# A change to a kernel

A Trainium2 kernel in raw Bass. Each change is traced through the code before it is run; then its result is given, and at the end why.

## The inputs

From the reference program:

~~~python
D_MODEL = 1024
BATCH = 1
SEQ = 512
DEPTH = 1
MEM_LEN = 256
HEAD_DIM = 64
CHUNK = 128
A_GROUPS = 4
A_WIDTH = D_MODEL // 2
A_GROUP_W = A_WIDTH // A_GROUPS
SWA_HEADS = 4
SWA_KV_HEADS = 2
SWA_WIDTH = SWA_HEADS * HEAD_DIM
SWA_KV_WIDTH = SWA_KV_HEADS * HEAD_DIM
WINDOW = 128
MEM_HEADS = 4
MEM_WIDTH = MEM_HEADS * HEAD_DIM
MIX_WIDTH = A_WIDTH + SWA_WIDTH + MEM_WIDTH
IN_WIDTH = 2 * A_WIDTH + SWA_WIDTH + 2 * SWA_KV_WIDTH + MEM_WIDTH + MIX_WIDTH
N_BUCKETS = 32
MAX_DISTANCE = 128
EPS = 1e-6
NEG = -1e30
CHUNK_2 = 64
Q_BLOCK = 128
N_HEADS = 16
N_KV_HEADS = 4
ROPE_DIM = HEAD_DIM // 4
ROPE_THETA = 500000.0
IDX_HEADS = 8
IDX_DIM = 64
TOPK_MAX = 256
SSD_D_INNER = 2 * D_MODEL
SSD_HEAD_DIM = 64
SSD_HEADS = SSD_D_INNER // SSD_HEAD_DIM
SSD_GROUPS = 4
SSD_STATE = 128
SSD_CONV = 4
SSD_XBC = SSD_D_INNER + 2 * SSD_GROUPS * SSD_STATE
N_EXPERT_GROUPS = 4
EXPERTS_PER_GROUP = 8
EXPERT_TOPK = 2
EXPERT_HIDDEN = 256
Q_W = N_HEADS * HEAD_DIM
IN_PROJ_W = sum(SPLITS)
def setup_inputs(seed=0):
    out = dict(first_inputs(seed))
    for name, value in second_inputs(seed + 1).items():
        if name != "x":
            out[name + "_2"] = value
    return out
def setup_inputs(seed=0):
    import zlib
    import numpy as np
    out = dict(_drawn_inputs(seed))
    spreads = {}
    factors = {'mem_norm_g': 4.134,
     'v_norm_b': 4.674,
     'attn_sinks': 4.891,
     'attn_norm_2': 2.69,
     'q_norm_2': 8.0,
     'k_norm_2': 7.108,
     'idx_k_norm_2': 5.445,
     'conv_b_2': 2.752,
     'ssd_norm_2': 3.827,
     'ffn_norm_2': 2.819,
     'b_route_group_2': 4.547,
     'b_route_expert_2': 5.974,
     'd_skip_2': 2.997}
    for name, (base, spread) in spreads.items():
        noise = np.random.default_rng([zlib.crc32(name.encode()), seed]).standard_normal(out[name].shape)
        drawn = base * np.exp(spread * noise) if base else spread * noise
        out[name] = __import__('jax').numpy.asarray(drawn.astype(out[name].dtype))
    for name, factor in factors.items():
        out[name] = (out[name] * factor).astype(out[name].dtype)
    return out
~~~

## The kernel

This version passes the check below. Parts that the changes do not touch are left out, as marked.

~~~python
from contextlib import ExitStack, contextmanager
import numpy as np
import concourse.bass as bass
from concourse import mybir
F32 = mybir.dt.float32
F32R = mybir.dt.float32r
ALU = mybir.AluOpType
ACT = mybir.ActivationFunctionType
AX = mybir.AxisListType
P = 128
S = 512
D = 1024
TT = S // P
KC = D // P
HALF = KC // 2
EPS = 1e-6
NEG = -1e30
MEM = 256
HD = 64
A_U, A_V, SQKV, MQ, Z1 = 0, 512, 1024, 1536, 1792
Q2, KV2, IQ2, IK2, Z2, XBC2, DT2, GA2, GB2 = 0, 1024, 1536, 2048, 2120, 4168, 7240, 7272, 8296
SMALL = 104
TOPK = 128
ARENA = 198
N_EXP = 32
HID = 256
SLOTS = (2 * S - N_EXP) // P + N_EXP
ROWS_A = {"pre": 0, "mem": 8, "attn": 16, "ffn": 24, "ssd": 32, "conv_b": 48}
N_ROWS_A, N_ROWS_B = 72, 96
class Turns:
    def __init__(self, eng, full, free):
        self.eng, self.full, self.free = eng, full, free
        self.k, self.off, self.half = 0, 0, 0
    def take(self):
        s = self.k % 2
        if self.k >= 2:
            self.eng.wait_ge(self.free[s], self.half + self.k // 2)
        self.k += 1
        return s
    def settle(self):
        for s in range(2):
            self.eng.wait_ge(self.free[s], (self.k + 1 - s) // 2)
    def see(self):
        s = self.k % 2
        self.k += 1
        self.eng.wait_ge(self.full, self.off + self.k)
        return s
    def skip(self, n=1):
        self.k += n
    @contextmanager
    def loop(self, count, per):
        first = self.k
        with self.eng.Fori(0, count) as i:
            self.off, self.half = i * per, i * (per // 2)
            yield i
        assert self.k == first + per and per % 2 == 0
        self.off = self.half = 0
        self.k = first + per * count
def query_block(b):
    return TT - 1 - b // 4
# ... lines 61 to 78 left out
def bc(ap, axis, n):
    a = ap.unsqueeze(axis)
    shape = list(a.shape)
    shape[axis] = n
    return a.broadcast_to(shape)
def matmul3(pe, out, x, w, first, last):
    pe.matmul(out, x[0], w[0], start=first, stop=False)
    pe.matmul(out, x[1], w[0], start=False, stop=False)
    return pe.matmul(out, x[0], w[1], start=False, stop=last)
def slot_steps(eng, step):
    rounds = (SLOTS - 1) // 3
    step(0, 0)
    with eng.Fori(0, rounds) as i:
        for j in (1, 2, 3):
            step(3 * i + j, j % 3)
    for s in range(3 * rounds + 1, SLOTS):
        step(s, s % 3)
def program(nc, d, out):
    w1, w2 = d["w_in"][0], d["w_in_2"][0]
    x1_dram = nc.dram_tensor("x1_scratch", [S, D], F32, kind="Internal").ap()
    bias_dram = nc.dram_tensor("bias_scratch", [4, 384], F32, kind="Internal").ap()
    rows_dram = nc.dram_tensor("rows_scratch", [S, D], F32, kind="Internal").ap()
    y_dram = nc.dram_tensor("y_scratch", [SLOTS * P, D], F32, kind="Internal").ap()
    mT_dram = nc.dram_tensor("merged_scratch", [P, KC, S], F32, kind="Internal").ap()
    gates_dram = [nc.dram_tensor(f"gate_scratch{i}", [P, 4, 512], F32, kind="Internal").ap() for i in range(4)]
    e_gate, e_up, e_down = (d[n][0].rearrange("g e k n -> (g e) k n") for n in ("w_gate_2", "w_up_2", "w_down_2"))
    with ExitStack() as ctx:
        def sb(name, shape, dt=F32):
            return ctx.enter_context(nc.sbuf_tensor(name, shape, dt))
        def sem(name):
            return ctx.enter_context(nc.semaphore(name))
# ... lines 110 to 121 left out
        st = sb("st", [P, 10, 64])
        top = sb("top", [P, 2, 8])
        sm = sb("sm", [P, 6, 4, 4])
        ps = [ctx.enter_context(nc.psum_tensor(f"ps{i}", [P, 4, 512], F32)) for i in range(2)]
# ... lines 126 to 128 left out
        def at(name, kib, shape, dt=F32):
            size = int(np.prod(shape[1:])) * 4
            assert kib * 1024 + size <= ARENA * 1024, name
            return nc.alloc_sbuf_tensor_at(name, shape, dt, offset=base + int(kib * 1024))
# ... lines 133 to 139 left out
        vtmp = at("vtmp", 16, [P, TT, 512])
        yT = at("yT", 32, [P, KC, S])
        relb, bucket = at("relb", 32, [32, 4]), at("bucket", 33, [32, 384])
        outside, brow = at("outside", 35, [4, 384]), at("brow", 37, [4, 384])
        rows_a, rows_b = at("rows_a", 40, [N_ROWS_A, P]), at("rows_b", 41, [N_ROWS_B, P])
        uT, vt = at("uT", 48, [P, 4, S]), at("vt", 56, [P, TT, 512])
        zT = at("zT", 64, [P, KC, S])
        memb = at("memb", 64, [P, 2, D])
        qT1, mqT = at("qT1", 80, [P, 2, S]), at("mqT", 84, [P, 2, S])
        kT1, sv1 = at("kT1", 88, [P, S]), at("sv1", 90, [P, TT, P])
        mkT, mv = at("mkT", 92, [P, 2, MEM]), at("mv", 94, [P, 2, MEM])
        v_g, v_b, b_s = at("v_g", 96, [P, 512]), at("v_b", 98, [P, 512]), at("b_s", 100, [P, 4, P])
        post_g = at("post_g", 102, [P, D])
        wsp, wspT = at("wsp", 106, [P, 4, P]), at("wspT", 108, [P, 4, P])
        bias, bias_r = at("bias", 106, [P, 4, 256]), at("bias_r", 110, [P, 4, 256])
        yt1 = at("yt1", 114, [P, 2, 256])
        junk1 = at("junk1", 116, [P, 512])
        sg = at("sg", 0, [P, KC, S])
        qt = at("qt", 16, [P, TT, 1024])
        yah = at("yah", 16, [P, KC, S], F32R)
        iqt, iqT = at("iqt", 32, [P, TT, 512]), at("iqT", 40, [P, 4, S])
        yal = at("yal", 32, [P, KC, S], F32R)
        kvt, kT2 = at("kvt", 48, [P, TT, 512]), at("kT2", 56, [P, 2, S])
        qT2, sel = at("qT2", 60, [P, 8, S]), at("sel", 76, [P, TT, S])
        yt2, rot = at("yt2", 84, [P, 2, 256]), at("rot", 86, [P, 2, TT, 128])
        ikt = at("ikt", 90, [P, TT, P])
        pT2, pr2 = at("pT2", 92, [P, 4, 512]), at("pr2", 100, [P, 2, 4, 512])
        dtt = at("dtt", 0, [P, 8, TT, 32])
        sqr, rel = at("sqr", 92, [P, TT, 512]), at("rel", 100, [P, 4, 512])
        score, ikT = at("score", 108, [P, 3, 512]), at("ikT", 114, [P, S])
        smt = at("smt", 116, [P, TT, SMALL])
        mT = at("mT", 100, [P, KC, S])
# ... lines 172 to 206 left out
        def gain(name, k):
            return cols[:, ROWS_A[name] + k:ROWS_A[name] + k + 1]
# ... lines 209 to 214 left out
        cols_ready, setup_done = sem("cols_ready"), sem("setup_done")
        ss_ready, rms_ready, rows_ready = sem("ss_ready"), sem("rms_ready"), sem("rows_ready")
        hi_ready, lo_ready = sem("hi_ready"), sem("lo_ready")
        brow_ready, bias_out, bias_in = sem("brow_ready"), sem("bias_out"), sem("bias_in")
        wspT_ready, u_ready, v_ready, v_normed = sem("wspT_ready"), sem("u_ready"), sem("v_ready"), sem("v_normed")
        qkv1_ready, mkv_ready, z1_ready = sem("qkv1_ready"), sem("mkv_ready"), sem("z1_ready")
        max_ready, exp_ready, sink_ready = sem("max_ready"), sem("exp_ready"), sem("sink_ready")
        s_full, s_free, t_full, v_full, yt_full = (sem(n) for n in ("s_full", "s_free", "t_full", "v_full", "yt_full"))
        pT_ready, yt_ready, yT_ready = sem("pT_ready"), sem("yt_ready"), sem("yT_ready")
        wo_ready, x1_ready, x1_saved, x1_back = sem("wo_ready"), sem("x1_ready"), sem("x1_saved"), sem("x1_back")
        iq_ready, small_ready, kv_ready, q_ready = sem("iq_ready"), sem("small_ready"), sem("kv_ready"), sem("q_ready")
        iq_rows, k_rows, q_rows = sem("iq_rows"), sem("k_rows"), sem("q_rows")
        iqT_ready, kT_ready, qT_ready, rel_ready = sem("iqT_ready"), sem("kT_ready"), sem("qT_ready"), sem("rel_ready")
        sq_q_ready, sq_q_used = sem("sq_q_ready"), sem("sq_q_used")
        sq_ready, rel_used, sel_ready, sga_ready = sem("sq_ready"), sem("rel_used"), sem("sel_ready"), sem("sga_ready")
        conv_in, conv_out, xs_ready, xtok_ready = sem("conv_in"), sem("conv_out"), sem("xs_ready"), sem("xtok_ready")
        dt_step, dt_act = sem("dt_step"), sem("dt_act")
        acs_ready, e_ready, m_ready = sem("acs_ready"), sem("e_ready"), sem("m_ready")
        xd_ready, xe_ready, st_ready = sem("xd_ready"), sem("xe_ready"), sem("st_ready")
        mT_saved, mT_back, ssd_done, sgb_back = sem("mT_saved"), sem("mT_back"), sem("ssd_done"), sem("sgb_back")
# ... lines 235 to 247 left out
        JOBS = 38
        JOB_MQ, JOB_SMALL, JOB_Z = 4, 10, 26
        PARAMS = 0
# ... lines 251 to 275 left out
        PARAMS = 16 * len(params)
# ... lines 277 to 279 left out
            def tile(parts):
                n = tiles[0]
                if n >= 2:
                    sp.wait_ge(w_split, n - 1)
                for dst, src in parts(stage[:, n % 2]):
                    sp.dma_start(dst, src).then_inc(w_in_sem[n % 2], 16)
                tiles[0] += 1
            def halves(w, r0, c0, ncols=512):
                for h in range(2):
                    src = w[r0 + 512 * h:r0 + 512 * (h + 1), c0:c0 + ncols].rearrange("(k p) n -> p k n", p=P)
                    tile(lambda t, src=src: [(t[:, a:a + 2, 0:ncols], src[:, a:a + 2, :]) for a in (0, 2)])
# ... lines 291 to 347 left out
            def gate_up(e, b):
                for c, w in ((0, e_gate), (1, e_up)):
                    sp.dma_start(w_gu[b][:, c], w[bass.ds(e, 1)].rearrange("e (p k) n -> p (e k) n", p=P)).then_inc(gu_in[b], 16)
            def down(e, b):
                sp.dma_start(w_dn[b][:], e_down[bass.ds(e, 1)].rearrange("e (f p) n -> p (e f) n", p=P)).then_inc(dn_in[b], 16)
            def expert(s):
                return nc.sync.value_load(slot_e[0:1, bass.ds(s, 1)], min_val=0, max_val=N_EXP - 1)
            def store(s, b):
                sp.dma_start(y_dram[bass.ds(s * P, P), :], yg[b][:]).then_inc(y_out[b], 16)
# ... lines 357 to 383 left out
            def split(b, n):
                hi_, lo_, whole = w_hi[:, b, :, 0:n], w_lo[:, b, :, 0:n], stage[:, b, :, 0:n]
                nc.gpsimd.tensor_tensor(hi_, whole, unit[:].unsqueeze(1).broadcast_to([P, HALF, n]), ALU.mult)
                pool.drain()
                nc.gpsimd.tensor_tensor(lo_, whole, hi_.bitcast(F32), ALU.subtract).then_inc(w_split, 1)
            def split_job(i, n=512):
                for b in range(2):
                    pool.wait_ge(w_in_sem[b], 32 * i + 32)
                    pool.wait_ge(w_used, 2 * i + (b - 1))
                    split(b, n)
# ... lines 394 to 425 left out
        def _(pe):
            turns = Turns(pe, turn_full, turn_free)
            tile = [0, 0]
            def parts(t, *ix):
                return t[0][ix], t[1][ix]
            x_parts, w_parts, ya_parts = (hi, lo), (w_hi, w_lo), (yah, yal)
            everything = slice(None)
            def weights():
                b = tile[0] % 2
                pe.wait_ge(w_split, tile[1] + tile[0] + 1)
                tile[0] += 1
                return b
            def features(x=x_parts, chunks=4, n=S, more=None, ready=None):
                s = turns.take()
                for half in range(2):
                    if ready:
                        pe.wait_ge(lo_ready, ready - 1 + half)
                    b = weights()
                    for m in range(chunks):
                        for k in range(HALF):
                            w = parts(w_parts, everything, b, k)
                            w = tuple(a[:, P * m:P * (m + 1)] for a in w)
                            last = matmul3(pe, ps[s][:, m, 0:n], w, parts(x, everything, HALF * half + k, slice(0, n)),
                                           half == 0 and k == 0, half == 1 and k == HALF - 1)
                    if more:
                        last = more(s, b, half)
                    last.then_inc(w_used, 1)
                pe.drain().then_inc(turn_full, 1)
# ... lines 454 to 467 left out
            def turn_rows(rows, tiles=TT, chunks=KC):
                for c0 in range(0, chunks, 4):
                    s = turns.take()
                    for c in range(4):
                        for t in range(tiles):
                            last = pe.transpose(ps[s][:, c, P * t:P * (t + 1)], rows(t, c0 + c), ident[:])
                    last.then_inc(turn_full, 1)
# ... lines 475 to 484 left out
            def mem_values(s, b, half):
                for t in range(2):
                    for k in range(HALF):
                        last = matmul3(pe, ps[s][:, 2 + t, 0:MEM],
                                       parts(x_parts, everything, HALF * half + k, slice(P * t, P * (t + 1))),
                                       parts(w_parts, everything, b, k, slice(256, 512)),
                                       half == 0 and k == 0, half == 1 and k == HALF - 1)
                return last
# ... lines 493 to 495 left out
            def swa_values(s, b, half):
                for t in range(TT):
                    for k in range(HALF):
                        last = matmul3(pe, ps[s][:, 3, P * t:P * (t + 1)],
                                       parts(x_parts, everything, HALF * half + k, slice(P * t, P * (t + 1))),
                                       parts(w_parts, everything, b, k, slice(384, 512)),
                                       half == 0 and k == 0 and t == 0, half == 1 and k == HALF - 1 and t == TT - 1)
                return last
# ... lines 504 to 557 left out
                        for c in range(2):
                            last = pe.transpose(p_yt[:, P * c:P * (c + 1)], yt[:, b % 2, P * c:P * (c + 1)], ident[:])
                        last.then_inc(yt_full, 1)
                pe.wait_ge(s_free, base + batches)
                yt_free(batches)
            def scores1(b, s):
                n = b % 4
                for h in range(4):
                    if b < 4:
                        lanes = slice(HD * (h // 2), HD * (h // 2 + 1))
                        q, k = qT1[lanes, h % 2, P * n:P * (n + 1)], kT1[lanes, P * max(n - 1, 0):P * (n + 1)]
                    else:
                        lanes = slice(HD * (h % 2), HD * (h % 2 + 1))
                        q, k = mqT[lanes, h // 2, P * n:P * (n + 1)], mkT[lanes, h // 2, :]
                    last = pe.matmul(s[:, h, 0:k.shape[1]], q, k, start=True, stop=True)
                return last
            def values1(b, h, kb):
                if b < 4:
                    return sv1[:, max(b - 1, 0) + kb, HD * (h // 2):HD * (h // 2 + 1)]
                return mv[:, kb, HD * h:HD * (h + 1)]
            pe.wait_ge(qkv1_ready, 2)
            pe.wait_ge(mkv_ready, 1)
            attention(8, scores1, values1, lambda b: 1 if b == 0 else 2, lambda b: pr1[:, b % 2], lambda b: pT1, yt1, 0,
# ... lines 581 to 609 left out
            for c in range(2):
                for t in range(TT):
                    last = pe.transpose(ps[s][:, c, P * t:P * (t + 1)], kvt[:, t, P * c:P * (c + 1)], ident[:])
            last.then_inc(turn_full, 1)
            features()
            features()
            pe.wait_ge(q_rows, 1)
            turn_rows(lambda t, c: qt[:, t, P * c:P * (c + 1)])
            features()
            def scores2(b, s):
                n, g = query_block(b), b % 4
                lanes = slice(HD * (g % 2), HD * (g % 2 + 1))
                for i in range(4):
                    last = pe.matmul(s[:, i, 0:P * (n + 1)], qT2[lanes, 4 * (g // 2) + i, P * n:P * (n + 1)],
                                     kT2[lanes, g // 2, 0:P * (n + 1)], start=True, stop=True)
                return last
            pe.wait_ge(kT_ready, 1)
            pe.wait_ge(qT_ready, 2)
            attention(16, scores2, lambda b, h, kb: kvt[:, kb, 256 + HD * (b % 4):256 + HD * (b % 4 + 1)],
                      lambda b: query_block(b) + 1, lambda b: pr2[:, b % 2], lambda b: pT2, yt2, 8,
                      lambda b: pe.wait_ge(yal_ready, b) if b else pe.wait_ge(yT_ready, 8))
            pe.wait_ge(yal_ready, 16)
            features(ya_parts)
            features(ya_parts)
            def turn_back(n):
                pe.wait_ge(xs_ready, n)
                s = turns.take()
                src = bT if n == 1 else xsT
                for t in range(TT):
                    for c in range(4):
                        last = pe.transpose(ps[s][:, t, P * c:P * (c + 1)], src[:, c, P * t:P * (t + 1)], ident[:])
                last.then_inc(turn_full, 1)
# ... lines 642 to 718 left out
            def turn_slot(s, b, first=False):
                for k in range(KC):
                    last = pe.transpose(p_rows[:, k // 4, P * (k % 4):P * (k % 4 + 1)], xg[b][:, k:D:KC], ident[:])
                last.then_inc(turned, 1)
            def project(b):
                for k in range(KC):
                    last = pe.matmul(p_gu, xT[:, k, :], w_gu[b][:, :, k, :], start=(k == 0), stop=(k == KC - 1))
                last.then_inc(gu_done, 1)
            def down(s, b):
                pe.wait_ge(actT_ready, s + 1)
                for c in range(2):
                    for f in range(2):
                        last = pe.matmul(p_dn[:, c, :], actT[:, f, :], w_dn[b][:, f, 512 * c:512 * (c + 1)], start=(f == 0), stop=(f == 1))
                last.then_inc(dn_done, 1)
# ... lines 733 to 766 left out
        def _(act_eng):
            A = act_eng
# ... lines 769 to 771 left out
            def norm(rows, n, junk, k):
                for t in range(n):
                    A.activation(junk, rows(t), ACT.Square, accum_out=st[:, 0, k + t:k + t + 1])
                    A.drain()
                A.drain()
                A.activation(st[:, 1, k:k + n], st[:, 0, k:k + n], ACT.Sqrt, scale=1.0 / D, bias=st[:, 9, 0:1]).then_inc(rms_ready, 1)
            def high_parts(name, first=0, n=S, chunks=KC):
                for c0 in range(0, chunks, 4):
                    s = turns.see()
                    for c in range(4):
                        A.activation(hi[:, c0 + c, 0:n], ps[s][:, c, 0:n], ACT.Copy, scale=gain(name, first + c0 + c))\
                            .then_inc(hi_ready, 1)
            def softmax(b, base, width, src, dst, sinks_too):
                k = b % 4
                A.wait_ge(max_ready, base + b + 1)
                for h in range(4):
                    last = A.activation(dst[:, h, 0:width], src[:, h, 0:width], ACT.Exp, bias=sm[:, 2, k, h:h + 1],
                                        accum_out=sm[:, 1, k, h:h + 1])
                if sinks_too:
                    last = A.activation(sm[:, 4, k, :], sm[:, 3, k, :], ACT.Exp)
                last.then_inc(exp_ready, 1)
            A.wait_ge(setup_done, 1)
            A.wait_ge(mem_in, 16)
            norm(lambda t: memb[:, t, :], 2, yT[:, 6:8, :].rearrange("p c n -> p (c n)"), 0)
            A.wait_ge(cols_ready, 1)
            turns.skip()
            high_parts("mem", n=MEM)
            A.wait_ge(x_in, 16)
            norm(lambda t: xres[:, t, :], TT, yT[:, 6:8, :].rearrange("p c n -> p (c n)"), 4)
            s = turns.see()
            A.activation(mkT[:], ps[s][:, 0:2, 0:MEM], ACT.Copy)
            A.activation(mv[:], ps[s][:, 2:4, 0:MEM], ACT.Copy).then_inc(mkv_ready, 1)
            A.drain().then_inc(turn_free[s], 1)
            high_parts("pre")
            s = turns.see()
            for h in range(4):
                A.activation(qT1[HD * (h // 2):HD * (h // 2 + 1), h % 2, :], ps[s][HD * (h % 2):HD * (h % 2 + 1), h // 2, :],
                             ACT.Copy, scale=HD ** -0.5)
            A.activation(kT1[:], ps[s][:, 2, :], ACT.Copy)
            A.activation(sv1[:], ps[s][:, 3, :].rearrange("p (t n) -> p t n", t=TT), ACT.Copy).then_inc(qkv1_ready, 1)
            A.drain().then_inc(turn_free[s], 1)
            s = turns.see()
            A.activation(vt[:], ps[s][:], ACT.Gelu_apprx_tanh).then_inc(v_ready, 1)
            A.drain().then_inc(turn_free[s], 1)
            A.wait_ge(v_ready, 2)
            A.activation(st[:, 4, 0:16], st[:, 3, 0:16], ACT.Sqrt, scale=1.0 / P, bias=st[:, 9, 0:1]).then_inc(rms_ready, 1)
            s = turns.see()
            A.activation(uT[:], ps[s][:], ACT.Gelu_apprx_tanh).then_inc(u_ready, 1)
            A.drain().then_inc(turn_free[s], 1)
            s = turns.see()
            A.activation(mqT[:], ps[s][:, 0:2, :], ACT.Copy, scale=HD ** -0.5).then_inc(qkv1_ready, 1)
            A.drain().then_inc(turn_free[s], 1)
            for c in range(2):
# ... lines 825 to 829 left out
            def turned_probabilities(b, base, width, dst):
                for half in range(2):
                    A.wait_ge(t_full, 2 * (base + b) + half + 1)
                    A.activation(dst[:, 2 * half:2 * half + 2, 0:width], p_t[:, :, 0:width], ACT.Copy).then_inc(pT_ready, 1)
            for i in range(8 + 3):
                if i < 4:
# ... lines 836 to 842 left out
                if b >= 0:
                    A.wait_ge(yt_full, b + 1)
                    c0, n = (4, b) if b < 4 else (6, b - 4)
                    A.activation(yT[:, c0:c0 + 2, P * n:P * (n + 1)],
                                 p_yt[:, 0:256].rearrange("p (c t) -> p c t", c=2), ACT.Copy).then_inc(yT_ready, 1)
            for c0 in (0, 4):
                A.wait_ge(z1_ready, 3 + c0 // 4)
                A.activation(hi[:, c0:c0 + 4, :], yT[:, c0:c0 + 4, :], ACT.Copy).then_inc(hi_ready, 4)
            for c in range(2):
                s = turns.see()
                A.activation(xn[:, :, 512 * c:512 * (c + 1)], ps[s][:], ACT.Copy).then_inc(wo_ready, 1)
                A.drain().then_inc(turn_free[s], 1)
            norm(lambda t: xn[:, t, :], TT, yT[:, 0:2, :].rearrange("p c n -> p (c n)"), 8)
# ... lines 856 to 858 left out
            s = turns.see()
            A.activation(iqt[:], ps[s][:], ACT.Copy).then_inc(iq_ready, 1)
            A.drain().then_inc(turn_free[s], 1)
            s = turns.see()
            A.activation(smt[:], ps[s][:, :, 0:SMALL], ACT.Copy).then_inc(small_ready, 1)
            A.drain().then_inc(turn_free[s], 1)
            A.wait_ge(sq_ready, 1)
            A.activation(st[:, 4, 16:20], st[:, 3, 16:20], ACT.Sqrt, scale=1.0 / HD, bias=st[:, 9, 0:1]).then_inc(rms_ready, 1)
            s = turns.see()
            A.activation(kvt[:], ps[s][:], ACT.Copy).then_inc(kv_ready, 1)
            A.drain().then_inc(turn_free[s], 1)
            s = turns.see()
            A.activation(iqT[:], ps[s][:], ACT.Copy, scale=HD ** -0.5).then_inc(iqT_ready, 1)
            A.drain().then_inc(turn_free[s], 1)
            s = turns.see()
            A.activation(ikT[:], ps[s][:, 0, :], ACT.Copy).then_inc(iqT_ready, 1)
            A.drain().then_inc(turn_free[s], 1)
            A.wait_ge(sq_ready, 2)
            A.activation(st[:, 4, 20:36], st[:, 3, 20:36], ACT.Sqrt, scale=1.0 / HD, bias=st[:, 9, 0:1]).then_inc(rms_ready, 1)
            for i in range(6):
                s = turns.see()
# ... lines 880 to 883 left out
                A.drain().then_inc(turn_free[s], 1)
                if i in (1, 3):
                    s = turns.see()
                    A.activation(qt[:, :, 256 * (i - 1):256 * (i - 1) + 512], ps[s][:], ACT.Copy).then_inc(q_ready, 1)
                    if i == 3:
                        A.wait_ge(sq_q_used, 1)
                    A.activation(sqr[:], ps[s][:], ACT.Square).then_inc(sq_q_ready, 1)
                    A.drain().then_inc(turn_free[s], 1)
            s = turns.see()
            A.activation(kT2[:], ps[s][:, 0:2, :], ACT.Copy).then_inc(kT_ready, 1)
            A.drain().then_inc(turn_free[s], 1)
            A.wait_ge(x1_saved, 16)
            def gate_a(c):
                s = turns.see()
                A.activation(sg[:, 4 * c:4 * c + 4, :], ps[s][:], ACT.Tanh, scale=0.5).then_inc(sga_ready, 1)
                A.drain().then_inc(turn_free[s], 1)
            gate_a(0)
            s = turns.see()
            A.activation(gate_early[:], ps[s][:], ACT.Tanh, scale=0.5)
            A.drain().then_inc(turn_free[s], 1)
            A.dma_start(gates_dram[0], gate_early[:]).then_inc(gate_saved[0], 16)
            A.wait_ge(sq_ready, 3)
            A.activation(st[:, 7, 0:64], st[:, 6, 0:64], ACT.Sqrt, scale=1.0 / HD, bias=st[:, 9, 0:1]).then_inc(rms_ready, 1)
            A.wait_ge(gate_saved[0], 16)
            for c in range(2):
                s = turns.see()
                for j in range(2):
                    for odd in range(2):
                        last = A.activation(qT2[HD * j:HD * (j + 1), 4 * c + odd:4 * c + odd + 3:2, :],
                                            ps[s][HD * odd:HD * (odd + 1), 2 * j:2 * j + 2, :], ACT.Copy, scale=HD ** -0.5)
                last.then_inc(qT_ready, 1)
                A.drain().then_inc(turn_free[s], 1)
            gate_a(1)
            for i in range(16 + 3):
# ... lines 918 to 922 left out
                if b >= 0:
                    A.wait_ge(yt_full, 8 + b + 1)
                    n, g = query_block(b), b % 4
                    A.activation(yah[:, 2 * g:2 * g + 2, P * n:P * (n + 1)],
                                 p_yt[:, 0:256].rearrange("p (c t) -> p c t", c=2), ACT.Copy).then_inc(yT_ready, 1)
            turns.skip(2)
            A.wait_ge(dt_step, 1)
            A.activation(dtt[:, 1], dtt[:, 0], ACT.Abs)
            A.activation(dtt[:, 6, 0, :], a_log[:], ACT.Exp)
            A.drain()
            A.activation(dtt[:, 2], dtt[:, 1], ACT.Exp, scale=-1.0).then_inc(dt_act, 1)
            A.wait_ge(dt_step, 2)
            A.activation(dtt[:, 5], dtt[:, 3], ACT.Ln).then_inc(dt_act, 1)
            def into_conv(n):
                s = turns.see()
                if n > 1:
                    A.wait_ge(conv_out, n - 1)
                A.activation(cpad[:, :, 3:3 + S], ps[s][:], ACT.Copy).then_inc(conv_in, 1)
                A.drain().then_inc(turn_free[s], 1)
            def out_of_conv(n, dst):
                A.wait_ge(conv_out, n)
                A.activation(dst[:], dst[:], ACT.Silu).then_inc(xs_ready, 1)
            def rows_back(dst):
                s = turns.see()
                A.activation(dst, ps[s][:], ACT.Copy).then_inc(xtok_ready, 1)
                A.drain().then_inc(turn_free[s], 1)
            A.wait_ge(conv_in, 1)
# ... lines 950 to 956 left out
            def z_half(i):
                s = turns.see()
                place = gate_out[(i + 2) % 4]
                if i >= 2:
                    A.wait_ge(gate_saved[1], 16)
                A.activation(place[:], ps[s][:, :, 0:256], ACT.Silu)
                A.drain().then_inc(turn_free[s], 1)
                A.dma_start(gates_dram[2 + i // 2][:, :, 256 * (i % 2):256 * (i % 2 + 1)], place[:]).then_inc(gate_saved[2 + i], 16)
# ... lines 965 to 976 left out
            for c in range(TT):
# ... lines 978 to 982 left out
                for half in range(2):
# ... lines 984 to 989 left out
                    for g in (2 * half, 2 * half + 1):
                        e = decay[:, 8 * g:8 * g + 8, :]
                        A.activation(e, e, ACT.Exp, scale=-1.0).then_inc(e_ready, 1)
                z_half(c)
                turns.skip(1 + (c > 0) + (c < TT - 1))
            def squares(g):
                A.wait_ge(gated, g + 1)
                for t in range(TT):
                    A.activation(junk3[:], xtok[:, t, 512 * g:512 * (g + 1)], ACT.Square,
                                 accum_out=st[:, 0, 32 + 4 * g + t:33 + 4 * g + t])
                    A.drain()
            def roots(r):
                k = 32 + 8 * r
                A.activation(st[:, 1, k:k + 8], st[:, 0, k:k + 8], ACT.Sqrt, scale=1.0 / 512, bias=st[:, 9, 0:1]).then_inc(rms_ready, 1)
            squares(0)
            squares(1)
# ... lines 1006 to 1017 left out
            for c0 in (0, 4):
                A.wait_ge(mT_ready, 1 + c0 // 4)
                if c0 == 0:
                    A.wait_ge(w_used, 2 * JOBS - 5)
                A.activation(hi[:, c0:c0 + 4, :], mT[:, c0:c0 + 4, :], ACT.Copy, scale=0.5).then_inc(hi_ready, 4)
            turns.skip(2)
            A.wait_ge(x2_ready, 1)
            norm(lambda t: xres[:, t, :], TT, junk4[:], 16)
            s = turns.see()
            for c in range(4):
                A.activation(hT[:, c, :], ps[s][:, c, :], ACT.Copy, scale=gain("ffn", c)).then_inc(hi_ready, 1)
            A.drain().then_inc(turn_free[s], 1)
            turns.skip(4)
# ... lines 1031 to 1034 left out
            def evacuate(s, b, stored):
                A.wait_ge(dn_done, s + 1)
                if stored is not None:
                    A.wait_ge(y_out[b], 16 * stored)
                A.activation(yg[b][:].rearrange("p (c n) -> p c n", c=2), ps[1][:, 0:2, :], ACT.Copy).then_inc(y_ready, 1)
            def step(s, b, stored, first=False):
                A.wait_ge(gu_done, s + 1)
                if not first:
                    A.wait_ge(act_ready, s)
                A.activation(sa[:], ps[0][:, 0, 0:HID], ACT.Silu).then_inc(sa_ready, 1)
                if not first:
                    evacuate(s - 1, (b - 1) % 3, stored)
                A.wait_ge(act_turned, s + 1)
                A.activation(actT[:].rearrange("p f n -> p (f n)"), ps[0][:, 1, 0:2 * P], ACT.Copy).then_inc(actT_ready, 1)
            step(0, 0, None, first=True)
            for s in (1, 2, 3):
# ... lines 1051 to 1058 left out
        def _(V):
            turns = Turns(V, turn_full, turn_free)
            his = [0]
            def unit_rows(dst, rows, n, count, k):
                V.wait_ge(rms_ready, count)
                V.reciprocal(st[:, 2, k:k + n], st[:, 1, k:k + n])
                V.drain()
                for t in range(n):
                    last = V.tensor_scalar(dst(t), rows(t), st[:, 2, k + t:k + t + 1], None, ALU.mult)
                return last
            def low_parts(name, first=0, n=S, chunks=KC):
                for c0 in range(0, chunks, 4):
                    s = turns.see()
                    for c in range(4):
                        his[0] += 1
                        V.wait_ge(hi_ready, his[0])
                        last = V.scalar_tensor_tensor(lo[:, c0 + c, 0:n], ps[s][:, c, 0:n], gain(name, first + c0 + c),
                                                      hi[:, c0 + c, 0:n].bitcast(F32), ALU.mult, ALU.subtract)
                    last.then_inc(lo_ready, 1)
                    V.drain().then_inc(turn_free[s], 1)
            def rope(x, heads):
                a, b = x[:, :, :, 0:8], x[:, :, :, 8:16]
                c, s = bc(cos[:], 2, heads), bc(sin[:], 2, heads)
                a_s, b_s_ = (rot[:, i, :, 0:8 * heads].rearrange("p t (h f) -> p t h f", h=heads) for i in range(2))
                V.tensor_tensor(a_s, a, s, ALU.mult)
                V.tensor_tensor(b_s_, b, s, ALU.mult)
                V.drain()
                V.tensor_tensor(a, a, c, ALU.mult)
                V.tensor_tensor(b, b, c, ALU.mult)
                V.drain()
                V.tensor_tensor(a, a, b_s_, ALU.subtract)
                return V.tensor_tensor(b, b, a_s, ALU.add)
            V.memset(st[:, 9, :], EPS).then_inc(setup_done, 1)
            V.memset(ones[:], 1.0)
            V.wait_ge(par_in, PARAMS)
            s = turns.see()
            V.tensor_copy(cols[:], ps[s][:, 0, 0:N_ROWS_A + N_ROWS_B]).then_inc(cols_ready, 1)
            V.tensor_tensor(brow[:], ps[s][0:4, 1, 0:384], outside[:], ALU.add).then_inc(brow_ready, 1)
            V.tensor_tensor(wspT[:], ps[s][:, 2, :].rearrange("p (g t) -> p g t", g=4), bc(tri[:], 1, 4), ALU.mult)\
                .then_inc(wspT_ready, 1)
            V.drain().then_inc(turn_free[s], 1)
            unit_rows(lambda t: xn[:, t, :], lambda t: memb[:, t, :], 2, 1, 0).then_inc(rows_ready, 1)
            V.drain()
            low_parts("mem", n=MEM)
            unit_rows(lambda t: xn[:, t, :], lambda t: xres[:, t, :], TT, 2, 4).then_inc(rows_ready, 1)
            turns.skip()
            low_parts("pre")
            turns.skip()
            turns.skip()
            V.wait_ge(v_ready, 1)
            v4 = vt[:].rearrange("p t (g c) -> p (t g) c", g=4)
            t4 = vtmp[:].rearrange("p t (g c) -> p (t g) c", g=4)
            V.tensor_reduce(st[:, 3, 0:16], v4, AX.X, ALU.add)
            V.drain()
            V.tensor_scalar(st[:, 5, 0:16], st[:, 3, 0:16], 1.0 / P, None, ALU.mult)
            V.drain()
            V.tensor_tensor(v4, v4, bc(st[:, 5, 0:16], 2, P), ALU.subtract)
# ... lines 1116 to 1118 left out
            V.tensor_reduce(st[:, 3, 0:16], t4, AX.X, ALU.add).then_inc(v_ready, 1)
            V.wait_ge(rms_ready, 3)
            V.reciprocal(st[:, 5, 0:16], st[:, 4, 0:16])
            V.drain()
# ... lines 1123 to 1185 left out
            turns.skip(2)
            V.wait_ge(rms_ready, 4)
            V.reciprocal(st[:, 2, 8:8 + TT], st[:, 1, 8:8 + TT])
            V.drain()
# ... lines 1190 to 1204 left out
            V.drain()
            V.tensor_reduce(st[:, 3, 16:20], ikt[:, :, 0:HD], AX.X, ALU.add).then_inc(sq_ready, 1)
            V.wait_ge(rms_ready, 6)
            V.reciprocal(st[:, 5, 16:20], st[:, 4, 16:20])
            V.drain()
# ... lines 1210 to 1216 left out
            def norm_heads(x, heads, gains, root):
                t = x.shape[1]
                x3 = x.rearrange("p t (h d) -> p t h d", h=heads)
                V.tensor_tensor(x3, x3, bc(root, 3, HD), ALU.mult)
                V.drain()
                return V.tensor_tensor(x3, x3, gains[:].unsqueeze(1).unsqueeze(1).broadcast_to([P, t, heads, HD]), ALU.mult)
# ... lines 1223 to 1227 left out
            V.drain()
            V.tensor_reduce(st[:, 3, 20:36], sq_k.rearrange("p t (h d) -> p t h d", h=4), AX.X, ALU.add).then_inc(sq_ready, 1)
            V.wait_ge(rms_ready, 7)
            V.reciprocal(st[:, 5, 20:36], st[:, 4, 20:36])
            V.drain()
# ... lines 1233 to 1239 left out
            for n in range(1, TT):
                w = P * (n + 1)
                row = score[:, n - 1, 0:w]
                for h4 in range(2):
                    turns.skip()
                    V.wait_ge(rel_ready, 2 * n - 1 + h4)
                    for h in range(4):
                        k = 4 * h4 + h
                        iw = smt[:, n, HD + k:HD + k + 1]
                        if k == 0:
                            last = V.tensor_scalar(row, rel[:, h, 0:w], iw, None, ALU.mult)
                        else:
                            last = V.scalar_tensor_tensor(row, rel[:, h, 0:w], iw, row, ALU.mult, ALU.add)
                        if h == 3:
                            last.then_inc(rel_used, 1)
                        V.drain()
                if n < TT - 1:
                    turns.skip()
                V.memset(score[0:64, n - 1, P * n + 64:w], -1e38)
                V.drain()
                for r in range(TOPK // 8):
                    V.max(top[:, r % 2, :], row)
                    V.drain()
                    V.match_replace(row, top[:, r % 2, :], row, -3e38)
                    V.drain()
                V.tensor_scalar(sel[:, n, 0:w], row, -2e38, NEG, ALU.is_gt, ALU.mult)
                if n > 1:
                    c = n - 2
                    V.wait_ge(sq_q_ready, c + 1)
                    V.tensor_reduce(st[:, 6, 0:64].rearrange("p (t h) -> p t h", t=TT)[:, :, 8 * c:8 * c + 8],
                                    sqr[:].rearrange("p t (h d) -> p t h d", h=8), AX.X, ALU.add).then_inc(sq_q_used, 1)
            turns.skip(3)
            V.drain().then_inc(sq_ready, 1)
            V.wait_ge(q_ready, 2)
            V.wait_ge(rms_ready, 8)
            V.reciprocal(st[:, 8, 0:64], st[:, 7, 0:64])
            V.drain()
            norm_heads(qt[:], 16, q_g, st[:, 8, 0:64].rearrange("p (t h) -> p t h", t=TT))
            V.drain()
            rope(qt[:].rearrange("p t (h d) -> p t h d", h=16), 16).then_inc(q_rows, 1)
            turns.skip(3)
            for i in range(16 + 3):
                if i < 16:
# ... lines 1283 to 1285 left out
                    for h in range(4):
                        V.tensor_tensor_reduce(pr2[:, i % 2, h, 0:width], p_s[:, h, 0:width], sel[:, n, 0:width],
                                               1.0, -3e38, ALU.add, ALU.max, sm[:, 0, k, h:h + 1])
                    V.drain().then_inc(s_free, 1)
                    V.tensor_scalar(sm[:, 2, k, :], sm[:, 0, k, :], -1.0, None, ALU.mult).then_inc(max_ready, 1)
# ... lines 1291 to 1333 left out
                def tap(k, c):
                    j = N_ROWS_A + 24 * k + c0 + c
                    return cols[:, j:j + 1]
# ... lines 1337 to 1391 left out
            def gate_group(g):
                yg = xtok[:, :, 512 * g:512 * (g + 1)]
                V.tensor_tensor(yg, yg, sz[g][:], ALU.mult).then_inc(gated, 1)
            def unit_groups(r):
                k = 32 + 8 * r
                V.wait_ge(rms_ready, 9 + r)
                V.reciprocal(st[:, 2, k:k + 8], st[:, 1, k:k + 8])
                V.drain()
                for g in (2 * r, 2 * r + 1):
                    for t in range(TT):
                        yg = xtok[:, t, 512 * g:512 * (g + 1)]
                        last = V.tensor_scalar(yg, yg, st[:, 2, 32 + 4 * g + t:33 + 4 * g + t], None, ALU.mult)
                last.then_inc(y_rows, 1)
# ... lines 1405 to 1449 left out
            def first_max(hot, x, m, key, n):
                V.tensor_tensor(hot, x, bc(m, 2, n), ALU.is_equal)
                V.drain()
                V.tensor_tensor(hot, hot, bc(order[:, 0:n], 1, TT), ALU.mult)
                V.drain()
                V.tensor_reduce(key, hot, AX.X, ALU.max)
                V.drain()
                V.tensor_tensor(hot, hot, bc(key, 2, n), ALU.is_equal)
                V.drain()
# ... lines 1459 to 1548 left out
            def rows_slot(s):
                V.wait_ge(turned, s + 1)
                V.tensor_tensor(xT[:], ps[0][:, 2:4, :].rearrange("p c (k t) -> p (c k) t", t=P), bc(ffn_kp[:], 2, P), ALU.mult)\
                    .then_inc(xT_ready, 1)
            def step(s, b, last=False):
                if not last:
                    rows_slot(s + 1)
                V.wait_ge(sa_ready, s + 1)
                if not (isinstance(s, int) and s == 0):
                    V.wait_ge(act_turned, s)
                V.tensor_tensor(act[:], sa[:], ps[0][:, 0, HID:2 * HID], ALU.mult).then_inc(act_ready, 1)
# ... lines 1560 to 1573 left out
def kernel(**inputs):
    import concourse.bacc as bacc
    from concourse.bass_utils import run_bass_kernel_spmd
    nc = bacc.Bacc("TRN2", target_bir_lowering=False, num_devices=1)
    arrays = {n: np.ascontiguousarray(a) for n, a in inputs.items()}
    arrays.update(consts())
    d = {n: nc.dram_tensor(n, a.shape, mybir.dt.from_np(a.dtype), kind="ExternalInput").ap() for n, a in arrays.items()}
    out = nc.dram_tensor("out", [1, S, D], F32, kind="ExternalOutput").ap()
    program(nc, d, out)
    return run_bass_kernel_spmd(nc, [arrays], core_ids=[0]).results[0]["out"]
~~~

## The check

Each version is built for the chip and then run in the instruction-level simulator with its race detector on. The run must end, and the outputs must be finite and agree with the reference within bounds. A version can fail by a data race, a semaphore race, a deadlock, NaN or inf, wrong values, a read of memory that it has not written, or a refusal by the build. The simulator fills memory that was never written with NaN and refuses most reads of bytes that still belong to an earlier tile.

## Change 1, to the kernel above

~~~diff
--- before.py
+++ after.py
@@ -146,20 +146,20 @@
         zT = at("zT", 64, [P, KC, S])
         memb = at("memb", 64, [P, 2, D])
         qT1, mqT = at("qT1", 80, [P, 2, S]), at("mqT", 84, [P, 2, S])
-        kT1, sv1 = at("kT1", 88, [P, S]), at("sv1", 90, [P, TT, P])
-        mkT, mv = at("mkT", 92, [P, 2, MEM]), at("mv", 94, [P, 2, MEM])
+        kT1, sv1 = [at("kT1_lower", 88, [P, S]), at("kT1_upper", 28, [P, S])], at("sv1", 90, [P, TT, P])
+        mkT, mv = [at("mkT_lower", 92, [P, 2, MEM]), at("mkT_upper", 116, [P, 2, MEM])], at("mv", 94, [P, 2, MEM])
         v_g, v_b, b_s = at("v_g", 96, [P, 512]), at("v_b", 98, [P, 512]), at("b_s", 100, [P, 4, P])
         post_g = at("post_g", 102, [P, D])
         wsp, wspT = at("wsp", 106, [P, 4, P]), at("wspT", 108, [P, 4, P])
         bias, bias_r = at("bias", 106, [P, 4, 256]), at("bias_r", 110, [P, 4, 256])
         yt1 = at("yt1", 114, [P, 2, 256])
-        junk1 = at("junk1", 116, [P, 512])
         sg = at("sg", 0, [P, KC, S])
         qt = at("qt", 16, [P, TT, 1024])
         yah = at("yah", 16, [P, KC, S], F32R)
         iqt, iqT = at("iqt", 32, [P, TT, 512]), at("iqT", 40, [P, 4, S])
         yal = at("yal", 32, [P, KC, S], F32R)
-        kvt, kT2 = at("kvt", 48, [P, TT, 512]), at("kT2", 56, [P, 2, S])
+        kvt = at("kvt", 48, [P, TT, 512])
+        kT2 = [[at(f"kT2_{half}{c}", k, [P, S]) for c, k in enumerate(ks)] for half, ks in (("lower", (56, 58)), ("upper", (114, 90)))]
         qT2, sel = at("qT2", 60, [P, 8, S]), at("sel", 76, [P, TT, S])
         yt2, rot = at("yt2", 84, [P, 2, 256]), at("rot", 86, [P, 2, TT, 128])
         ikt = at("ikt", 90, [P, TT, P])
@@ -222,6 +222,7 @@
         s_full, s_free, t_full, v_full, yt_full = (sem(n) for n in ("s_full", "s_free", "t_full", "v_full", "yt_full"))
         pT_ready, yt_ready, yT_ready = sem("pT_ready"), sem("yt_ready"), sem("yT_ready")
         wo_ready, x1_ready, x1_saved, x1_back = sem("wo_ready"), sem("x1_ready"), sem("x1_saved"), sem("x1_back")
+        zeros_ready = sem("zeros_ready")
         iq_ready, small_ready, kv_ready, q_ready = sem("iq_ready"), sem("small_ready"), sem("kv_ready"), sem("q_ready")
         iq_rows, k_rows, q_rows = sem("iq_rows"), sem("k_rows"), sem("q_rows")
         iqT_ready, kT_ready, qT_ready, rel_ready = sem("iqT_ready"), sem("kT_ready"), sem("qT_ready"), sem("rel_ready")
@@ -564,11 +565,9 @@
                 n = b % 4
                 for h in range(4):
                     if b < 4:
-                        lanes = slice(HD * (h // 2), HD * (h // 2 + 1))
-                        q, k = qT1[lanes, h % 2, P * n:P * (n + 1)], kT1[lanes, P * max(n - 1, 0):P * (n + 1)]
+                        q, k = qT1[:, h % 2, P * n:P * (n + 1)], kT1[h // 2][:, P * max(n - 1, 0):P * (n + 1)]
                     else:
-                        lanes = slice(HD * (h % 2), HD * (h % 2 + 1))
-                        q, k = mqT[lanes, h // 2, P * n:P * (n + 1)], mkT[lanes, h // 2, :]
+                        q, k = mqT[:, h // 2, P * n:P * (n + 1)], mkT[h % 2][:, h // 2, :]
                     last = pe.matmul(s[:, h, 0:k.shape[1]], q, k, start=True, stop=True)
                 return last
             def values1(b, h, kb):
@@ -618,10 +617,9 @@
             features()
             def scores2(b, s):
                 n, g = query_block(b), b % 4
-                lanes = slice(HD * (g % 2), HD * (g % 2 + 1))
                 for i in range(4):
-                    last = pe.matmul(s[:, i, 0:P * (n + 1)], qT2[lanes, 4 * (g // 2) + i, P * n:P * (n + 1)],
-                                     kT2[lanes, g // 2, 0:P * (n + 1)], start=True, stop=True)
+                    last = pe.matmul(s[:, i, 0:P * (n + 1)], qT2[:, 4 * (g // 2) + i, P * n:P * (n + 1)],
+                                     kT2[g % 2][g // 2][:, 0:P * (n + 1)], start=True, stop=True)
                 return last
             pe.wait_ge(kT_ready, 1)
             pe.wait_ge(qT_ready, 2)
@@ -799,7 +797,9 @@
             A.wait_ge(x_in, 16)
             norm(lambda t: xres[:, t, :], TT, yT[:, 6:8, :].rearrange("p c n -> p (c n)"), 4)
             s = turns.see()
-            A.activation(mkT[:], ps[s][:, 0:2, 0:MEM], ACT.Copy)
+            for j in range(2):
+                lanes = slice(HD * j, HD * (j + 1))
+                A.activation(mkT[j][lanes], ps[s][lanes, 0:2, 0:MEM], ACT.Copy)
             A.activation(mv[:], ps[s][:, 2:4, 0:MEM], ACT.Copy).then_inc(mkv_ready, 1)
             A.drain().then_inc(turn_free[s], 1)
             high_parts("pre")
@@ -807,7 +807,9 @@
             for h in range(4):
                 A.activation(qT1[HD * (h // 2):HD * (h // 2 + 1), h % 2, :], ps[s][HD * (h % 2):HD * (h % 2 + 1), h // 2, :],
                              ACT.Copy, scale=HD ** -0.5)
-            A.activation(kT1[:], ps[s][:, 2, :], ACT.Copy)
+            for j in range(2):
+                lanes = slice(HD * j, HD * (j + 1))
+                A.activation(kT1[j][lanes], ps[s][lanes, 2, :], ACT.Copy)
             A.activation(sv1[:], ps[s][:, 3, :].rearrange("p (t n) -> p t n", t=TT), ACT.Copy).then_inc(qkv1_ready, 1)
             A.drain().then_inc(turn_free[s], 1)
             s = turns.see()
@@ -890,7 +892,12 @@
                     A.activation(sqr[:], ps[s][:], ACT.Square).then_inc(sq_q_ready, 1)
                     A.drain().then_inc(turn_free[s], 1)
             s = turns.see()
-            A.activation(kT2[:], ps[s][:, 0:2, :], ACT.Copy).then_inc(kT_ready, 1)
+            A.wait_ge(zeros_ready, 1)
+            for j in range(2):
+                lanes = slice(HD * j, HD * (j + 1))
+                for c in range(2):
+                    last = A.activation(kT2[j][c][lanes], ps[s][lanes, c, :], ACT.Copy)
+            last.then_inc(kT_ready, 1)
             A.drain().then_inc(turn_free[s], 1)
             A.wait_ge(x1_saved, 16)
             def gate_a(c):
@@ -898,12 +905,12 @@
                 A.activation(sg[:, 4 * c:4 * c + 4, :], ps[s][:], ACT.Tanh, scale=0.5).then_inc(sga_ready, 1)
                 A.drain().then_inc(turn_free[s], 1)
             gate_a(0)
+            A.wait_ge(sq_ready, 3)
+            A.activation(st[:, 7, 0:64], st[:, 6, 0:64], ACT.Sqrt, scale=1.0 / HD, bias=st[:, 9, 0:1]).then_inc(rms_ready, 1)
             s = turns.see()
             A.activation(gate_early[:], ps[s][:], ACT.Tanh, scale=0.5)
             A.drain().then_inc(turn_free[s], 1)
             A.dma_start(gates_dram[0], gate_early[:]).then_inc(gate_saved[0], 16)
-            A.wait_ge(sq_ready, 3)
-            A.activation(st[:, 7, 0:64], st[:, 6, 0:64], ACT.Sqrt, scale=1.0 / HD, bias=st[:, 9, 0:1]).then_inc(rms_ready, 1)
             A.wait_ge(gate_saved[0], 16)
             for c in range(2):
                 s = turns.see()
@@ -1090,6 +1097,9 @@
                 return V.tensor_tensor(b, b, a_s, ALU.add)
             V.memset(st[:, 9, :], EPS).then_inc(setup_done, 1)
             V.memset(ones[:], 1.0)
+            V.memset(kT1[0][HD:P], 0.0)
+            V.memset(mkT[0][HD:P], 0.0)
+            V.memset(mkT[1][0:HD], 0.0)
             V.wait_ge(par_in, PARAMS)
             s = turns.see()
             V.tensor_copy(cols[:], ps[s][:, 0, 0:N_ROWS_A + N_ROWS_B]).then_inc(cols_ready, 1)
@@ -1103,6 +1113,7 @@
             unit_rows(lambda t: xn[:, t, :], lambda t: xres[:, t, :], TT, 2, 4).then_inc(rows_ready, 1)
             turns.skip()
             low_parts("pre")
+            V.memset(kT1[1][0:HD], 0.0)
             turns.skip()
             turns.skip()
             V.wait_ge(v_ready, 1)
@@ -1255,6 +1266,11 @@
                         V.drain()
                 if n < TT - 1:
                     turns.skip()
+                if n == TT - 1:
+                    V.memset(kT2[0][0][HD:P], 0.0)
+                    V.memset(kT2[0][1][HD:P], 0.0)
+                    V.memset(kT2[1][1][0:HD], 0.0)
+                    V.memset(kT2[1][0][0:HD], 0.0).then_inc(zeros_ready, 1)
                 V.memset(score[0:64, n - 1, P * n + 64:w], -1e38)
                 V.drain()
                 for r in range(TOPK // 8):
~~~

### Trace

1. Hunks, in order.
- Layout: `kT1` becomes 88 (lower) and 28 (upper) KiB, 2 KiB each. `mkT` becomes 92 and 116. `junk1` goes. `kT2` becomes four [P,512] tiles of 2 KiB: lower at 56 and 58, upper at 114 and 90.
- New semaphore `zeros_ready`.
- `scores1` and `scores2` contract over 128 partitions, picking a half by index.
- ACT fills only its own 64 lanes of `mkT`, `kT1` and `kT2`. The `kT2` fill first waits `zeros_ready` 1.
- ACT moves the `sq_ready` 3 wait and Sqrt ahead of `gate_early`.
- V adds memsets: three at the start, one after `low_parts("pre")`, four at n == 3 of the selection loop, the last with `zeros_ready`.

2. Are the zero halves the right ones? `qT1[:, h % 2]` holds head h on partitions 64*(h//2), and `kT1[h // 2]` holds data on those lanes. For h = 0 the data is on 0:64 and `V.memset(kT1[0][HD:P], 0.0)` zeroes 64:128. For h = 2 the data is on 64:128 and `kT1[1][0:HD]` is zeroed. For the memory heads `mkT[h % 2]` matches `mqT` lanes 64*(h%2), with `mkT[0][HD:P]` and `mkT[1][0:HD]` zeroed. `kT2`: lower tiles zero HD:P, upper tiles zero 0:HD, all four covered. The products equal the former 64-row contractions as long as the zeros stay.

3. Are the operands legal? Memsets are fp32 to SBUF at start partition 0 or 64, and the ACT copies read and write the same lanes. Matmul operands are [128, 128] against [128, up to 512], so an output head fits one 2 KiB bank. Nothing is refused here.

4. Is the memset of `kT1[1][0:HD]` ordered before the PE read? V issues it after `low_parts("pre")`. Later V runs a `tensor_reduce`, a drain, and eventually the reduce with `.then_inc(v_ready, 1)`. ACT has `A.wait_ge(v_ready, 2)` before the copy to `mqT` that gives the second `qkv1_ready`, and PE has `pe.wait_ge(qkv1_ready, 2)` before attention. The drain completes the memset before the increment, so the chain holds. The earlier three memsets sit before the same chain.

5. What else lives at 28 and 116 KiB in the first phase? `vtmp` is 16 to 24, so 28 to 30 is clear of it. `yT` begins at 32. `yt1` is 114 to 116, `bias_r` 110 to 114. `smt` at 116 is written only after attention 1. The places of `xn`, `pr1` and `pT1` are among left-out lines, so 28 KiB is not settled by the printed code; the late memset suggests that bytes there are busy until `low_parts("pre")`.

6. Could the `zeros_ready` wait deadlock? ACT reaches it after its six `rel` turns (i = 0..5). V reaches n == 3 after `rel_ready` 6 and, for n = 2, `sq_q_ready` 1. ACT gives that at i = 1, and at i = 3 waits `sq_q_used` 1, which V gives at n = 2. The memsets at n == 3 need nothing beyond these. The moved `sq_ready` 3 wait needs `sq_q_ready` 2, given at i = 3. No cycle shows; the relu lines are left out.

7. Do the four memsets hit live bytes? `kT2_upper0` covers `ikT` (114 to 116). The last `ikT` score matmuls precede the `rel` that V awaited at n == 3. `kT2_upper1` covers `ikt` (90 to 92), already transposed into `ikT`. `score` is 108 + 6 = 114, so its end only touches the boundary. `rot` is 86 to 90. Nothing live is lost at that moment.

8. Who writes those bytes between the memset and the last read in attention 2? `pT2` [P,4,512] is 8 KiB, 92 to 100. `pr2` is `at("pr2", 100, [P, 2, 4, 512])`: 2*4*512*4 = 16384 bytes, 16 KiB, 100 to 116. Slot 1 starts at 108, and its head 3 at 108 + 6 = 114. So `pr2[:, 1, 3, :]` is 114 to 116 KiB, exactly `kT2[1][0]`.

9. Is that tile still needed when slot 1 is written? `kT2[g % 2][g // 2]` with g = 1 is `kT2[1][0]`, read at b = 1, 5, 9, 13.
- b = 0: n = 3, V writes `pr2[:, 0]`, no overlap.
- b = 1: n = 3, width 512. PE reads `kT2[1][0]` intact. Then V runs `V.tensor_tensor_reduce(pr2[:, i % 2, h, 0:width], ...)` with i = 1, h = 3, covering all 512 columns on 128 partitions, and ACT exponentiates in `pr2[:, b % 2]`.
- b = 3: slot 1, width 512, writes the same bytes again.
- b = 5: g = 1, n = 2. PE multiplies `qT2[:, 1 + ...]`, in fact `4 * (1 // 2) + i` = i, by `kT2[1][0][:, 0:384]`, which now holds probabilities or masked scores of another batch, with no zeros left in 0:64.
- b = 9 and 13: the same, with widths 256 and 128.
The copy into `kT2` happens once, before attention, so nothing restores the keys.

10. Race or wrong values? The reads at b = 1 precede V's writes through the score semaphore. V's write for b = 3 ends with `V.drain().then_inc(s_free, 1)`, and one score area serves all batches, so scores of b = 5 follow it if PE waits `s_free` there. ACT's exponentials for b = 3 are ordered if PE transposes b = 3 before scoring b = 5; the staging of ACT's loop suggests a lag of one, but the `attention` lines are partly left out. A reported race is therefore possible, not shown.

11. Size of the damage and finiteness: heads of group 1 for query blocks 2, 1 and 0 take scores from unrelated data. Masked entries lie near -1e30, and an exponential turns them to 0, so the tile holds values in [0, 1] once exponentiated and results stay finite. Correction on the masks: blocks 128 columns wide also use `sel` for n = 0, unaffected.

12. Forecast: the pipeline of zeros and waits closes, but `pr2` slot 1 head 3 lands on `kT2[1][0]` on every schedule. Finite wrong values in three quarters of one key group's queries come first; a race over ACT's writes is the lesser possibility.

Verdict before the run: it gives wrong values (chance of passing: 4 in 100).

### Result

The version read memory that it had not written, or went out of bounds.

~~~text
RuntimeError: Attempt to read data for sbuf tensor kT2_upper0_96 (id: 77) accessed memory that's potentially conflicting with
  - pr2_104 (line 132, 
~~~

## Trying a fix

Steps 8 and 9 already found it: `kT2_upper0` starts at 114 KiB, which is head 3 of slot 1 of the 16 KiB `pr2` at 100, the two tensors that the message names; the message is cut after "line 132,". A repair has to supply 2 KiB that no tile of attention 2 writes. The bytes of `rot` serve once the last rope uses the dead `score` bytes.

~~~diff
--- before.py
+++ after.py
@@ -160,5 +160,5 @@
         yal = at("yal", 32, [P, KC, S], F32R)
         kvt = at("kvt", 48, [P, TT, 512])
-        kT2 = [[at(f"kT2_{half}{c}", k, [P, S]) for c, k in enumerate(ks)] for half, ks in (("lower", (56, 58)), ("upper", (114, 90)))]
+        kT2 = [[at(f"kT2_{half}{c}", k, [P, S]) for c, k in enumerate(ks)] for half, ks in (("lower", (56, 58)), ("upper", (86, 90)))]
         qT2, sel = at("qT2", 60, [P, 8, S]), at("sel", 76, [P, TT, S])
         yt2, rot = at("yt2", 84, [P, 2, 256]), at("rot", 86, [P, 2, TT, 128])
@@ -168,4 +168,5 @@
         sqr, rel = at("sqr", 92, [P, TT, 512]), at("rel", 100, [P, 4, 512])
         score, ikT = at("score", 108, [P, 3, 512]), at("ikT", 114, [P, S])
+        rot_q = at("rot_q", 108, [P, 2, TT, 128])
         smt = at("smt", 116, [P, TT, SMALL])
         mT = at("mT", 100, [P, KC, S])
@@ -1084,8 +1085,8 @@
                     last.then_inc(lo_ready, 1)
                     V.drain().then_inc(turn_free[s], 1)
-            def rope(x, heads):
+            def rope(x, heads, scratch=rot):
                 a, b = x[:, :, :, 0:8], x[:, :, :, 8:16]
                 c, s = bc(cos[:], 2, heads), bc(sin[:], 2, heads)
-                a_s, b_s_ = (rot[:, i, :, 0:8 * heads].rearrange("p t (h f) -> p t h f", h=heads) for i in range(2))
+                a_s, b_s_ = (scratch[:, i, :, 0:8 * heads].rearrange("p t (h f) -> p t h f", h=heads) for i in range(2))
                 V.tensor_tensor(a_s, a, s, ALU.mult)
                 V.tensor_tensor(b_s_, b, s, ALU.mult)
@@ -1293,5 +1294,5 @@
             norm_heads(qt[:], 16, q_g, st[:, 8, 0:64].rearrange("p (t h) -> p t h", t=TT))
             V.drain()
-            rope(qt[:].rearrange("p t (h d) -> p t h d", h=16), 16).then_inc(q_rows, 1)
+            rope(qt[:].rearrange("p t (h d) -> p t h d", h=16), 16, rot_q).then_inc(q_rows, 1)
             turns.skip(3)
             for i in range(16 + 3):
~~~

The keys now occupy 86 to 88 KiB, between `yt2` and `kT2_upper1` and below `pT2`. The final rope uses 108 to 112 KiB after V has finished with `score` and before V writes slot 1 of `pr2`, with drains between. The space total does not grow. The remaining risk is a left-out tile at 86 or 90 KiB, or a later phase that overwrites those bytes before PE has read its last keys; this is less likely than a pass. Chance of passing: 80 in 100.

The patched version passed the check.

The run bears out, in the simulator, that `kT2_upper0` is safe at 86 KiB and that the last rope may use `rot_q` over the dead `score` bytes; the patched version was not run on a chip. The patch cures the fault and gives up no part of the change: the zero halves, the 128-row contractions and the order of events stay. No hunk was run alone. No left-out tile broke the placement, a risk the forecast had named.

## Why change 1 failed

The deciding rule comes from the check's text: most reads of bytes that still belong to an earlier tile are refused. Before the change `kT2` lay at 56 KiB, clear of the score rows, and `ikT`, the tile at 114 KiB, was dead by attention 2. The likely refused read is the one at b = 5. A chip would be harmed too (not run): it would contract queries with score or probability data in place of keys, on all 128 partitions.

The trace in hindsight. Steps 8 and 9 hold and decide the case. The wrong step is 12, which concluded "Finite wrong values", and the verdict repeats it. Step 10 states nothing false, but its question "Race or wrong values?" left out the refused read. The forecast assumed that the simulator would deliver the overwritten bytes to the matmul. The check says that it "refuses most reads of bytes that still belong to an earlier tile", and the two tiles are separate names placed by `at` on one range, so the run stops at a read and no output exists to compare.

Step 11's estimate of damage (query blocks 2, 1 and 0) describes a chip, not this run. Step 10's possible race over ACT's writes was neither shown nor reported. The patched version has no `kT2` tile under `pr2`, so it lacks that suspicion as well.

To carry over. When a tile is moved onto a hand-placed address, add up the full size, all slots and heads, of every buffer written while the tile is still to be read. Two names may share bytes when their uses do not overlap and waits or drains order them, as with `score` and `rot_q`. If a tile is read after another name has written its bytes, with no new write of the tile between, forecast for most reads a refused read in this simulator before wrong values.
